# A change to a kernel

A Trainium2 kernel in raw Bass. Each change is traced through the code before it is run; then its result is given, and at the end why.

## The inputs

From the reference program:

~~~python
D_MODEL = 1024
BATCH = 1
SEQ = 1024
DEPTH = 2
N_MIXERS = 2
N_ATTN_LAYERS = (DEPTH + 1) // 2
N_POOL_LAYERS = DEPTH // 2
N_HEADS = 8
HEAD_DIM = D_MODEL // (2 * N_HEADS)
V_DIM = 2 * HEAD_DIM
QK_WIDTH = 2 * N_HEADS * HEAD_DIM
ROT_DIM = HEAD_DIM // 4
ROPE_THETA = 500000.0
Q_BLOCK = 128
SUBLN_EPS = 1e-5
POOL_WINDOWS = (2, 4, 8, 16)
N_POOL_GROUPS = len(POOL_WINDOWS)
POOL_GROUP_DIM = D_MODEL // N_POOL_GROUPS
N_GROUPS = 4
EXPERTS_PER_GROUP = 8
N_EXPERTS = N_GROUPS * EXPERTS_PER_GROUP
TOP_K = 2
D_EXPERT = D_MODEL // 2
MOE_BLOCK = 128
ROUTER_BIAS_SCALE = 0.01
DEEPNORM_ALPHA = (2 * DEPTH) ** 0.25
DEEPNORM_BETA = (8 * DEPTH) ** -0.25
LN_EPS = 1e-5
CHUNK = 64
EPS = 1e-6
ROPE_THETA_2 = 10000.0
RET_HEADS = 4
RET_HEAD_DIM = 64
RET_WIDTH = RET_HEADS * RET_HEAD_DIM
MLA_HEADS = 8
MLA_NOPE = 64
MLA_ROPE = 32
MLA_V = 64
MLA_WIDTH = MLA_HEADS * MLA_V
MLA_Q_RANK = 256
MLA_KV_RANK = 128
GLA_HEADS = 4
GLA_DK = 32
GLA_DV = 64
GLA_KWIDTH = GLA_HEADS * GLA_DK
def setup_inputs(seed=0):
    out = dict(first_inputs(seed))
    for name, value in second_inputs(seed + 1).items():
        if name != "x":
            out[name + "_2"] = value
    return out
def setup_inputs(seed=0):
    import zlib
    import numpy as np
    out = dict(_drawn_inputs(seed))
    spreads = {}
    factors = {'attn_lk1': 3.566,
     'attn_lq2': 4.2,
     'attn_sub_g': 4.379,
     'pool_scale': 6.112,
     'moe_b_grp_router': 6.973,
     'moe_b_exp_router': 5.045,
     'norm_w_2': 6.9,
     'ada_b_2': 2.87,
     'mla_q_norm_2': 8.0,
     'w_uq_2': 2.723,
     'mla_kv_norm_2': 8.0,
     'gla_b_g2_2': 8.0,
     'gla_norm_2': 8.0,
     'final_norm_2': 2.874}
    for name, (base, spread) in spreads.items():
        noise = np.random.default_rng([zlib.crc32(name.encode()), seed]).standard_normal(out[name].shape)
        drawn = base * np.exp(spread * noise) if base else spread * noise
        out[name] = jnp.asarray(drawn.astype(out[name].dtype))
    for name, factor in factors.items():
        out[name] = (out[name] * factor).astype(out[name].dtype)
    return out
~~~

## The kernel

This version passes the check below. Parts that the changes do not touch are left out, as marked.

~~~python
import math
from contextlib import ExitStack
import numpy as np
import concourse.bass as bass
from concourse import mybir
F32 = mybir.dt.float32
F32R = mybir.dt.float32r
I32 = mybir.dt.int32
F16 = mybir.dt.float16
ALU = mybir.AluOpType
ACT = mybir.ActivationFunctionType
AX = mybir.AxisListType
P = 128
SEQ = 1024
D = 1024
TILES = SEQ // P
KC = D // P
HALF = 512
# ... lines 19 to 31 left out
DE = D // 2
# ... lines 33 to 107 left out
    def sb(self, name, shape, dt=F32):
        return lined(self.nc, self.stack, f"{self.name}_{name}", shape, dt, self.name[:3] in ("qkv", "exp"))
    def ps(self, name, shape):
        return self.stack.enter_context(self.nc.psum_tensor(f"{self.name}_{name}", shape, F32))
    def sem(self, name):
        oldest = min(self.nc.free_semaphores, key=lambda n: (CLEARED.get(n, -1), n))
        s = self.nc.alloc_semaphore(f"{self.name}_{name}", num=oldest)
        self.sems.append(s)
        return s
# ... lines 117 to 122 left out
    def __init__(self, eng, sem, base=0):
        self.eng, self.sem, self.base, self.n = eng, sem, base, 0
# ... lines 125 to 183 left out
def part_hi(act, hi, src):
    return act.copy(hi, src)
def part_lo(dve, lo, src, hi):
    return dve.tensor_tensor(lo, src, hi.bitcast(F32), ALU.subtract)
def split_turn(t):
    return [2 * t - 2, 2 * t - 1] if 1 <= t <= TILES // 2 else []
class OutRows(Phase):
    EARLY = KC // 2
# ... lines 192 to 194 left out
    def __enter__(self):
        super().__enter__()
        self.raw_in = [self.sem(f"raw_in{k}") for k in range(KC)]
        return self
    def raw(self, weights, k):
        n = k % self.EARLY
        return (self.place if k < self.EARLY else weights.raw["gate"])[:, n * D:(n + 1) * D]
    def load(self, sp, weights, ks):
        for k in ks:
            sp.dma_start(self.raw(weights, k), self.src[k * P:(k + 1) * P, :]).then_inc(self.raw_in[k], 16)
    def load_early(self, sp):
        self.load(sp, None, range(self.EARLY))
class SplitRows:
    def __init__(self, ph, out_rows, weights, gain=None):
        self.rows, self.weights, self.gain = out_rows, weights, gain
        self.hi, self.lo = ph.sb("w_hi", [P, KC, D], F32R), ph.sb("w_lo", [P, KC, D], F32R)
        self.hi_ready, self.lo_ready = ph.sem("w_hi_ready"), ph.sem("w_lo_ready")
    def split_hi(self, act, k):
        act.wait_ge(self.rows.raw_in[k], 16)
        raw = self.rows.raw(self.weights, k)
        if self.gain is not None:
            act.activation(self.hi[:, k, :], raw, ACT.Copy, scale=self.gain).then_inc(self.hi_ready, 1)
        else:
            part_hi(act, self.hi[:, k, :], raw).then_inc(self.hi_ready, 1)
    def split_lo(self, dve, k):
        dve.wait_ge(self.hi_ready, k + 1)
        lo, raw, hi = self.lo[:, k, :], self.rows.raw(self.weights, k), self.hi[:, k, :]
        if self.gain is not None:
            dve.scalar_tensor_tensor(lo, raw, self.gain, hi.bitcast(F32), ALU.mult, ALU.subtract).then_inc(self.lo_ready, 1)
        else:
            part_lo(dve, lo, raw, hi).then_inc(self.lo_ready, 1)
# ... lines 226 to 235 left out
def phase_qkv(nc, K, x, w_qkv, qkv, early, y=None, positions=None, tabs=None):
    SLOTS = 4
    HH = HALF // HD
    with Phase(nc, "qkv") as ph:
        raw = early.raw()
# ... lines 241 to 248 left out
        tp_ready, x_hi, x_lo, w_hi, w_lo, acc_ready, acc_done, rope, row_done, zero_set, zeroed = (
            ph.sem(n) for n in ("tp_ready", "x_hi", "x_lo", "w_hi", "w_lo", "acc_ready", "acc_done",
                                "rope", "row_done", "zero_set", "zeroed"))
        x_in = [ph.sem(f"x_in{u}") for u in range(2)]
        raw_in = [ph.sem(f"raw_in{k}") for k in range(KC)]
# ... lines 254 to 265 left out
        with nc.Block() as block:
            @block.sync
            def _(sp):
                def load_raw(s, k):
                    if not (isinstance(s, int) and s == 0):
                        sp.wait_ge(w_lo, KC * s + (k + 1 - KC))
                        settle(sp)
                    sp.dma_start(raw[:, k, :], w_qkv[k * P:(k + 1) * P, bass.ds(columns(s), HALF)]).then_inc(raw_in[k], 16)
# ... lines 274 to 315 left out
                sp.wait_ge(w_lo, KC * NCHUNK)
# ... lines 317 to 331 left out
            def _(pe):
# ... lines 333 to 339 left out
                def chunk(s, u):
                    first = isinstance(s, int) and s == 0
                    if not first:
                        pe.wait_ge(w_lo, KC * s + KC)
                    for t in range(TILES):
# ... lines 345 to 349 left out
                        cols = slice(t * P, (t + 1) * P)
                        for k in range(KC):
                            if first and t == 0:
                                pe.wait_ge(w_lo, k + 1)
# ... lines 354 to 365 left out
            def _(act):
# ... lines 367 to 369 left out
                def x_his(i):
                    for b in range(2):
                        act.wait_ge(tp_ready, 2 * i + b + 1)
                        part_hi(act, xh[:, 4 * b:4 * b + 4, i * P:(i + 1) * P], tp[:, b, :, :]).then_inc(x_hi, 1)
                def w_his(s, u, k):
                    act.wait_ge(raw_in[k], 16 * s + 16)
                    part_hi(act, wh[:, u, k, :], raw[:, k, :]).then_inc(w_hi, 1)
# ... lines 377 to 397 left out
            def _(dve):
                dve.sem_inc(x_lo, 2)
                def x_los(i):
                    for b in range(2):
                        dve.wait_ge(x_hi, 2 * i + b + 1)
                        part = (slice(None), slice(4 * b, 4 * b + 4), slice(i * P, (i + 1) * P))
                        part_lo(dve, xl[part], tp[:, b, :, :], xh[part]).then_inc(x_lo, 1)
                def w_los(s, u, k):
                    dve.wait_ge(w_hi, KC * s + k + 1)
                    part_lo(dve, wl[:, u, k, :], raw[:, k, :], wh[:, u, k, :]).then_inc(w_lo, 1)
# ... lines 408 to 444 left out
class HeadAhead(Phase):
# ... lines 446 to 457 left out
    def raw(self):
# ... lines 459 to 477 left out
def phase_attention(nc, K, name, q, k, v, out, maps, dk, dv, mask, scale, totals, early, lam_parts=None, prefetch=None, out_rows=None):
# ... lines 479 to 488 left out
    def bank(n, use):
        return (len(USES) * n + USES.index(use)) % BANKS
# ... lines 491 to 498 left out
    with Phase(nc, name) as ph:
# ... lines 500 to 545 left out
        with nc.Block() as block:
# ... lines 547 to 591 left out
            def _(pe):
# ... lines 593 to 596 left out
                def taken(g):
# ... lines 598 to 603 left out
                    if use != "turn":
                        return t_copied, 3 * n + ("front", "back", "narrow").index(use) + 1
# ... lines 606 to 608 left out
                def bank_free(n, use):
                    what = taken(len(USES) * n + USES.index(use) - BANKS)
# ... lines 611 to 619 left out
                def scores(n, parts):
# ... lines 621 to 624 left out
                    for part in parts:
# ... lines 626 to 630 left out
                        if diff:
                            for c in range(0, cols, HALF):
                                w = min(HALF, cols - c)
                                for mp in range(maps):
                                    rows_ = slice(mp * dk, (mp + 1) * dk)
                                    last = nc.tensor.matmul(scores_of(n, part, mp)[:, c:c + w], qT[h % 2][rows_, i * P:(i + 1) * P],
                                                            kT[h % 2][rows_, c:c + w], start=True, stop=True)
                        else:
                            for a, b in pieces(n, part):
                                acc, tile = scores_of(n, part, 0)[:, a:b], slice(i * P, (i + 1) * P)
# ... lines 641 to 736 left out
            def _(act):
                def copy_k(at, part, h):
# ... lines 739 to 742 left out
                    else:
                        part_hi(act, half_of(kh, part, h), tp[0:dq, at, :, :]).then_inc(k_hi, 1)
# ... lines 745 to 747 left out
                def copy_t(n, use, at, count):
                    act.wait_ge(t_ready, 3 * n + ("front", "back", "narrow").index(use) + 1)
# ... lines 750 to 800 left out
            def _(dve):
                ch = Chain(dve, own)
                first_ch = Chain(dve, prefetch.dve_own) if prefetch else None
                def lo_k(at, part, h):
                    dve.wait_ge(k_hi, 2 * (h - 1) + part + 1)
                    part_lo(dve, half_of(kl, part, h), tp[0:dq, at, :, :], half_of(kh, part, h)).then_inc(k_copied, 1)
# ... lines 807 to 956 left out
def phase_out_norm(nc, K, name, mix, out_rows, h_in, g, b, w_gr, b_gr, w_er, b_er, h_out, logits, weights,
# ... lines 958 to 961 left out
    with Phase(nc, name) as ph:
# ... lines 963 to 986 left out
        with nc.Block() as block:
            @block.sync
            def _(sp):
# ... lines 990 to 1001 left out
                out_rows.load(sp, weights, range(OutRows.EARLY, KC))
# ... lines 1003 to 1023 left out
            def _(pe):
# ... lines 1025 to 1043 left out
                def products(i, c, k):
                    u, s = i % 2, slice(c * HALF, (c + 1) * HALF)
                    nc.tensor.matmul(acc[:, c, :], xh[:, u, k, :], w.hi[:, k, s], start=(k == 0), stop=False)
                    nc.tensor.matmul(acc[:, c, :], xh[:, u, k, :], w.lo[:, k, s], start=False, stop=False)
                    return nc.tensor.matmul(acc[:, c, :], xl[:, u, k, :], w.hi[:, k, s], start=False, stop=(k == KC - 1))
# ... lines 1049 to 1088 left out
            def _(act):
# ... lines 1090 to 1095 left out
                def x_his(i):
                    for bnk in range(2):
                        act.wait_ge(xp_ready, 2 * i + bnk + 1)
                        part_hi(act, xh[:, i % 2, 4 * bnk:4 * bnk + 4, :], xp[:, bnk, :, :]).then_inc(x_hi, 1)
# ... lines 1100 to 1108 left out
                for k in range(2):
                    w.split_hi(act, k)
                x_his(0)
                for k in range(2, 4):
                    w.split_hi(act, k)
                square(1)
                for k in range(4, KC):
                    w.split_hi(act, k)
# ... lines 1117 to 1126 left out
            def _(dve):
# ... lines 1128 to 1144 left out
                def x_los(i):
                    for bnk in range(2):
                        dve.wait_ge(x_hi, 2 * i + bnk + 1)
                        s = slice(4 * bnk, 4 * bnk + 4)
                        part_lo(dve, xl[:, i % 2, s, :], xp[:, bnk, :, :], xh[:, i % 2, s, :]).then_inc(x_lo, 1)
                def residual(i, c):
                    if c == 0:
                        dve.wait_ge(res_in, 16 * i + 16)
                    s = slice(c * HALF, (c + 1) * HALF)
# ... lines 1154 to 1171 left out
                w.split_lo(dve, 0)
                head_norm(0)
                w.split_lo(dve, 1)
                x_los(0)
                for k in range(2, 4):
                    w.split_lo(dve, k)
                head_sums(1)
                w.split_lo(dve, 4)
                head_norm(1)
                for k in range(5, KC):
                    w.split_lo(dve, k)
# ... lines 1183 to 1231 left out
        before, iota_h = ph.sb("before_h", [P, P], F16), ph.sb("iota_h", [P, P], F16)
# ... lines 1233 to 1373 left out
class ExpertWeights(Phase):
    NAMES = ("gate", "up", "down")
# ... lines 1376 to 1379 left out
    def __enter__(self):
        super().__enter__()
        self.raw = {n: self.sb(n, [P, KC * DE]) for n in self.NAMES}
# ... lines 1383 to 1385 left out
    def load_piece(self, sp, n, e, q):
# ... lines 1387 to 1389 left out
        sp.dma_start(self.raw[n][:, q * width:(q + 1) * width].rearrange("p (k n) -> p k n", k=rows_ // P),
# ... lines 1391 to 1394 left out
def phase_experts(nc, K, name, h, weights, tok_i, row_i, first_i, blk_i, pairs_i, y, prefetch=None):
# ... lines 1396 to 1398 left out
    with Phase(nc, name) as ph:
        hi, lo = ({n: ph.sb(f"{n}_{part}", [P, KC * DE], F32R) for n in weights.NAMES} for part in ("hi", "lo"))
# ... lines 1401 to 1414 left out
        w_hi, w_lo = ({n: ph.sem(f"{n}_{part}_ready") for n in weights.NAMES} for part in ("hi", "lo"))
# ... lines 1416 to 1421 left out
        def matrix(n, ks):
            return [part[n][:, :].rearrange("p (k n) -> p k n", k=ks) for part in (hi, lo)]
        with nc.Block() as block:
            @block.sync
            def _(sp):
                n = early_pairs(sp)
                def matrix_in(m, b):
                    e = sp.value_load(blk_i[0:1, b:b + 1] if isinstance(b, int) else blk_i[0:1, bass.ds(b, 1)],
                                      min_val=0, max_val=EXPERTS - 1)
                    for q in range(PIECES):
                        sp.wait_ge(w_lo[m], PIECES * b + (q + 1 - PIECES))
# ... lines 1433 to 1486 left out
            def _(pe):
                n = early_pairs(pe)
                x_parts = operand((xh, xl), KC, slice(None))
                h_parts = operand((hTh, hTl), FC, slice(None))
# ... lines 1491 to 1496 left out
                def gate(b):
                    pe.wait_ge(x_lo, 2 * b + 2)
                    pe.wait_ge(w_lo["gate"], PIECES * b + PIECES)
                    if not (isinstance(b, int) and b == 0):
                        pe.wait_ge(silu_done, b)
                    split_product(nc, gp[:, :], x_parts, operand(matrix("gate", KC), KC, slice(None))).then_inc(g_ready, 1)
                def up_product(b):
                    pe.wait_ge(w_lo["up"], PIECES * b + PIECES)
                    split_product(nc, up[:, :], x_parts, operand(matrix("up", KC), KC, slice(None))).then_inc(u_ready, 1)
# ... lines 1506 to 1510 left out
                def down(b):
                    pe.wait_ge(hT_lo, b + 1)
                    pe.wait_ge(w_lo["down"], PIECES * b + PIECES)
                    for c in range(2):
                        pe.wait_ge(y_done, 2 * b + (c + 1))
                        split_product(nc, yp[:, c, :], h_parts,
                                      operand(matrix("down", FC), FC, slice(c * HALF, (c + 1) * HALF))).then_inc(y_ready, 1)
# ... lines 1518 to 1540 left out
            def _(act):
# ... lines 1542 to 1544 left out
                def x_his(b):
                    for bnk in range(2):
                        act.wait_ge(tp_ready, 2 * b + (bnk + 1))
                        part_hi(act, xh[:, 4 * bnk:4 * bnk + 4, :], tp[:, bnk, :, :]).then_inc(x_hi, 1)
                def w_his(m, b):
                    for q in range(PIECES):
                        s = slice(q * PW, (q + 1) * PW)
                        act.wait_ge(weights.loaded[m][q], 16 * b + 16)
                        part_hi(act, hi[m][:, s], weights.raw[m][:, s]).then_inc(w_hi[m], 1)
# ... lines 1554 to 1558 left out
                def h_hi(b):
                    act.wait_ge(hp_ready, b + 1)
                    part_hi(act, hTh[:, :, :], hp[:, :, :]).then_inc(hT_hi, 1)
# ... lines 1562 to 1602 left out
            def _(dve):
                n = early_pairs(dve)
                def x_los(b):
                    for bnk in range(2):
                        dve.wait_ge(x_hi, 2 * b + (bnk + 1))
                        part_lo(dve, xl[:, 4 * bnk:4 * bnk + 4, :], tp[:, bnk, :, :], xh[:, 4 * bnk:4 * bnk + 4, :]).then_inc(x_lo, 1)
                def w_los(m, b):
                    for q in range(PIECES):
                        s = slice(q * PW, (q + 1) * PW)
                        dve.wait_ge(w_hi[m], PIECES * b + (q + 1))
                        part_lo(dve, lo[m][:, s], weights.raw[m][:, s], hi[m][:, s]).then_inc(w_lo[m], 1)
# ... lines 1614 to 1617 left out
                def h_lo(b):
                    dve.wait_ge(hT_hi, b + 1)
                    part_lo(dve, hTl[:, :, :], hp[:, :, :], hTh[:, :, :]).then_inc(hT_lo, 1)
# ... lines 1621 to 1660 left out
class Combine:
    YB = 3
    def __init__(self, ph, K, ahead, y, gates, dest_i, out, yin, r, hn, banks, diagonals, narrow=TILES):
        self.NARROW = narrow
        self.K, self.y, self.gates, self.dest_i, self.out = K, y, gates, dest_i, out
        self.ahead, self.gb, self.hin, self.small_in, self.h_in = ahead, ahead.gb, ahead.hin, ahead.small_in, ahead.h_in
# ... lines 1667 to 1712 left out
    def sums(self, nc, pe, i):
# ... lines 1714 to 1716 left out
        for c in range(2):
# ... lines 1718 to 1720 left out
            s = slice(c * HALF, (c + 1) * HALF)
# ... lines 1722 to 1724 left out
    def add(self, dve, ch, i):
# ... lines 1726 to 1731 left out
        for c in range(2):
            n = 2 * i + c
            s = slice(c * HALF, (c + 1) * HALF)
# ... lines 1735 to 1839 left out
def phase_combine_pool(nc, K, ahead, y, gates, dest_i, out, w_in, w_grp, ls, counts, mix, modulation, out_rows):
# ... lines 1841 to 1845 left out
    with Phase(nc, "pool") as ph:
# ... lines 1847 to 1880 left out
        with nc.Block() as block:
# ... lines 1882 to 1892 left out
            def _(sp):
                def load_w(g):
                    s = slice(g * PG, (g + 1) * PG)
# ... lines 1896 to 1902 left out
                for i in range(TILES):
                    if i + cb.HB < TILES:
                        cb.load(sp, i + cb.HB)
                    if i in W_LOADS:
                        load_w(NG - 1 - W_LOADS.index(i))
# ... lines 1908 to 2039 left out
            def _(dve):
# ... lines 2041 to 2048 left out
                def window(n):
# ... lines 2050 to 2054 left out
                    while step < POOL_WINDOWS[g]:
                        lo = 2 * step - 1
                        ch(dve.tensor_tensor(s[:, at % 2, lo:], src[:, lo:], src[:, lo - step:PADW + HALF - step], ALU.add))
# ... lines 2058 to 2099 left out
def phase_project(nc, K, name, x, w_in, q_norm, w_uq, kv_norm, w_ukv, mod, tabs, proj, mq, mk, mkv, head, experts=None):
# ... lines 2101 to 2107 left out
    with Phase(nc, name) as ph:
        raw = head.raw() if experts is None else ph.sb("raw", [P, KC, HALF])
# ... lines 2110 to 2145 left out
        (raw_in, mod_in, tab_in, small_in, x_sq, x_pow, h_ready, tp_ready, h_hi, h_lo, w_hi, w_lo, acc_ready, acc_done,
         row_done, ms_ready, lr_ready, lat_ready, lt_ready, latT_ready, lp_ready, lp_copied, mla_done,
         own, pool_own) = (ph.sem(n) for n in (
            "raw_in", "mod_in", "tab_in", "small_in", "x_sq", "x_pow", "h_ready", "tp_ready", "h_hi", "h_lo", "w_hi",
            "w_lo", "acc_ready", "acc_done", "row_done", "ms_ready", "lr_ready", "lat_ready", "lt_ready", "latT_ready",
# ... lines 2151 to 2166 left out
        with nc.Block() as block:
            @block.sync
            def _(sp):
                def load_raw(s):
                    if s > 0:
                        sp.wait_ge(w_lo, KC * s)
                    sp.dma_start(raw[:, :, 0:width(s)], w_in[:, PIECES[s][0]:PIECES[s][1]].rearrange("(k p) n -> p k n", p=P)).then_inc(raw_in, 16)
# ... lines 2174 to 2208 left out
                for s, t, n in steps:
# ... lines 2210 to 2227 left out
                    if s == NP - 2 and t == TILES - 1:
                        sp.wait_ge(w_lo, KC * NP)
# ... lines 2230 to 2265 left out
            def _(pe):
# ... lines 2267 to 2305 left out
                for s, t, n in steps:
# ... lines 2307 to 2311 left out
                    if t == 0:
                        pe.wait_ge(w_lo, KC * (s + 1))
# ... lines 2314 to 2331 left out
            def _(act):
# ... lines 2333 to 2346 left out
                def h_his(i):
                    for b in range(2):
                        act.wait_ge(tp_ready, 2 * i + b + 1)
                        part_hi(act, hh[:, 4 * b:4 * b + 4, i * P:(i + 1) * P], tp[:, b, :, :]).then_inc(h_hi, 1)
                def w_his(s, k):
                    act.wait_ge(raw_in, 16 * s + 16)
                    if cb is not None and s == 1:
                        act.wait_ge(cb.rp_ready, 2 * TILES)
                    part_hi(act, wh[s % 2][:, k, 0:width(s)], raw[:, k, 0:width(s)]).then_inc(w_hi, 1)
# ... lines 2356 to 2403 left out
            def _(dve):
# ... lines 2405 to 2411 left out
                def h_los(i):
                    for b in range(2):
                        dve.wait_ge(h_hi, 2 * i + b + 1)
                        part = (slice(None), slice(4 * b, 4 * b + 4), slice(i * P, (i + 1) * P))
                        part_lo(dve, hl[part], tp[:, b, :, :], hh[part]).then_inc(h_lo, 1)
                def w_los(s, k):
                    dve.wait_ge(w_hi, KC * s + k + 1)
                    part_lo(dve, wl[s % 2][:, k, 0:width(s)], raw[:, k, 0:width(s)], wh[s % 2][:, k, 0:width(s)]).then_inc(w_lo, 1)
# ... lines 2420 to 2510 left out
                        dve.wait_ge(tab_in, 16)
                        dve.wait_ge(small_in, 64)
                    dve.wait_ge(acc_done, n + 1 + AB)
                    if s == ROTATED:
                        retention_qk(t, row[:, n % SLOTS, :])
                    if s == LATENT:
                        latents(t, row[:, n % SLOTS, :])
                    dve.sem_inc(row_done, 1)
                    if s == NP - 1 and 3 <= t <= 4:
                        head.copy_q(dve, tp[:, t - 3], t - 3)
                    for k in split_at(s, t):
                        w_los(s + 1, k)
                    j = latent_tile(s, t)
                    if j is not None:
                        finish_mla(j)
def mla_columns(ap, base, step, width):
    return lambda h: ap[:, h * step + base:h * step + base + width].rearrange("(t p) c -> p t c", p=P)
def mla_attention(nc, K, name, mq, mk, mkv, out, totals, head, ahead):
    phase_attention(nc, K, name, mla_columns(mq, 0, MQ, MQ), mla_columns(mk, 0, MQ, MQ), mla_columns(mkv, NOPE, NOPE + MV, MV),
                    mla_columns(out, 0, MV, MV), 1, MQ, MV, K["chunked"], MQ ** -0.5, totals, head, prefetch=ahead)
class MixAhead(Phase):
    SEGS = (("rq", "rk"), ("rz", "rz"), ("mz", "gk"), ("gg", "gz"))
    RAWS = 5
# ... lines 2534 to 2540 stand in the diff
    def __enter__(self):
        super().__enter__()
# ... lines 2543 to 2550 stand in the diff
        self.zs = self.sb("zs", [P, 2, D])
        self.small_in, self.silu_done = self.sem("small_in"), self.sem("silu_done")
        self.row_in, self.vv_in = ([self.sem(f"{n}{b}") for b in range(2)] for n in ("row_in", "vv_in"))
        self.rkT, self.rqm = self.sb("rkT", [P, 2, 2, P]), self.sb("rqm", [P, 2, RH, P])
        self.rqw, self.rkw = self.sb("rqw", [P, 2, RH, P]), self.sb("rkw", [P, 2, RH * RD])
        self.gkT, self.gqm, self.ggT = self.sb("gkT", [P, 2, P]), self.sb("gqm", [P, 2, GH, P]), self.sb("ggT", [GRANK, 2, P])
        self.z, self.ab, self.mn, self.sg, self.la, self.cum = (self.sb(n, [P, P]) for n in ("z", "ab", "mn", "sg", "la", "cum"))
        self.few, self.elast = self.sb("few", [P, 8]), self.sb("elast", [P, 2, 2])
        self.last2 = self.few[:, 0:2]
        self.epos, self.eneg, self.el = (self.sb(n, [P, P]) for n in ("epos", "eneg", "el"))
        self.qpos, self.qneg = self.sb("qpos", [P, 2, GH, P]), self.sb("qneg", [P, GH, P])
        self.kneg, self.kpos, self.kwT = (self.sb(n, [P, P]) for n in ("kneg", "kpos", "kwT"))
        self.a_r = self.sb("a_r", [P, 2, RH, CH])
        (self.rqm_zero, self.t_ready, self.t_copied, self.rs_ready, self.ab_ready, self.sg_ready, self.cum_ready, self.exps_ready,
         self.q_past, self.q_ready, self.ar_ready, self.rqw_ready, self.rkw_ready, self.act_own, self.dve_own) = (
            self.sem(n) for n in ("rqm_zero", "t_ready", "t_copied", "rs_ready", "ab_ready", "sg_ready", "cum_ready", "exps_ready",
                                  "q_past", "q_ready", "ar_ready", "rqw_ready", "rkw_ready", "act_own", "dve_own"))
        return self
    def turn_front(self, nc, pe, K, bank, i):
        pe.wait_ge(self.row_in[i % 2], 16 * len(self.SEGS) * (i // 2 + 1))
        for n in range(4):
            last = nc.tensor.transpose(bank[:, n, :], self.row[:, i % 2, n * P:(n + 1) * P], K["ident"])
        last.then_inc(self.t_ready, 1)
# ... lines 2574 to 2577 left out
    def gate_and_retention(self, nc, bank, i):
        nc.tensor.matmul(bank[:, 3, :], self.g2[:, :], self.ggT[:, i % 2, :], start=True, stop=True)
        for p in range(2):
            for c in range(2):
                t = slice(c * CH, (c + 1) * CH)
# ... lines 2583 to 2585 left out
    def copy_front(self, act, bank, i):
        act.wait_ge(self.t_ready, 2 * i + 1)
        for h in range(2):
            r = slice(RD * h, RD * h + RD)
# ... lines 2590 to 2604 left out
    def exponents(self, act, i):
# ... lines 2606 to 2608 left out
        for c in range(2):
            t = slice(c * CH, (c + 1) * CH)
# ... lines 2611 to 2636 left out
        dve.tensor_tensor(self.qpos[:, i % 2], self.gqm[:, i % 2], self.over_heads(self.epos), ALU.mult).then_inc(self.q_past, 1)
    def other_operands(self, dve, ch, i):
        ch(dve.scalar_tensor_tensor(self.kpos[:, :], self.gkT[:, i % 2, :], GDK ** -0.5, self.epos[:, :], ALU.mult, ALU.mult))
        dve.tensor_tensor(self.qneg[:, :, :], self.gqm[:, i % 2], self.over_heads(self.eneg), ALU.mult).then_inc(self.q_ready, 1)
    def decayed_queries(self, pool, K, i):
        pool.wait_ge(self.t_copied, 2 * i + 1)
        pool.tensor_tensor(self.rqw[:, i % 2].rearrange("p (a b) c -> p a b c", a=2),
                           self.rqm[:, i % 2].rearrange("p (a b) c -> p a b c", a=2),
                           K["rqw"].rearrange("p (a c) -> p a c", a=2).unsqueeze(2).to_broadcast([P, 2, 2, P]),
                           ALU.mult).then_inc(self.rqw_ready, 1)
    def decayed_keys(self, pool, K, i):
        pool.tensor_tensor(self.rkw[:, i % 2, :].rearrange("p (h c) -> p h c", h=RH), self.col(i, "rk").rearrange("p (h c) -> p h c", h=RH),
                           K["rkw"].unsqueeze(2).to_broadcast([P, RH, RD]), ALU.mult).then_inc(self.rkw_ready, 1)
    def first_on_pe(self, nc, pe, K, bank, n):
        for i, at in enumerate(self.FIRST):
            if n == at:
                if i > 0:
                    pe.wait_ge(self.ar_ready, i)
                self.turn_front(nc, pe, K, bank, i)
            if n == at + 1:
                pe.wait_ge(self.t_copied, 2 * i + 1)
                self.turn_back(nc, K, bank, i)
            if n == at + 2:
                pe.wait_ge(self.t_copied, 2 * i + 2)
# ... lines 2661 to 2675 stand in the diff
                    act.wait_ge(self.rqm_zero, 1)
                self.copy_front(act, bank, i)
            if n == at + 1:
                self.copy_back(act, K, bank, i)
            if n == at + 3:
                self.softplus(act, i)
# ... lines 2682 to 2690 stand in the diff
                self.retention_scores(dve, K, bank, i)
            if n == at + 4:
                self.gate_sums(dve, K, ch, i)
            if n == at + 6 and i == 0:
                self.past_operands(dve, ch, i)
            if n == at + 7 and i == 0:
                self.other_operands(dve, ch, i)
    def first_on_pool(self, pool, K):
        pool.memset(self.rqm[:, :, :, :], 0.0).then_inc(self.rqm_zero, 1)
        pool.wait_ge(self.rqm_zero, 1)
        for i in range(2):
            self.decayed_queries(pool, K, i)
            self.decayed_keys(pool, K, i)
# ... lines 2704 to 2711 stand in the diff
            c0, c1 = COLS[a][0], COLS[b][1]
            sp.dma_start(self.row[:, i % 2, at:at + c1 - c0], self.proj[i * P:(i + 1) * P, c0:c1]).then_inc(self.row_in[i % 2], 16)
            at += c1 - c0
    def col(self, i, name):
        at = 0
        for a, b in self.SEGS:
            if COLS[a][0] <= COLS[name][0] < COLS[b][1]:
                at += COLS[name][0] - COLS[a][0]
                return self.row[:, i % 2, at:at + COLS[name][1] - COLS[name][0]]
            at += COLS[b][1] - COLS[a][0]
    def silus(self, act, i):
        act.wait_ge(self.row_in[i % 2], 16 * len(self.SEGS) * (i // 2 + 1))
        for c, at in (("rz", 0), ("gz", 256), ("mz", HALF)):
            z = self.col(i, c)
            last = act.activation(self.zs[:, i % 2, at:at + z.shape[-1]], z, ACT.Silu)
        last.then_inc(self.silu_done, 1)
    def load_vv(self, sp, i):
        for n, c in enumerate(("rv", "gv")):
            sp.dma_start(self.vv[:, i % 2, n, :], self.proj[i * P:(i + 1) * P, COLS[c][0]:COLS[c][1]]).then_inc(self.vv_in[i % 2], 16)
    def load_first(self, nc, sp):
        for n in range(2):
            self.load_w(sp, n)
        sp.dma_start(self.g2[:, :], self.w_g2).then_inc(self.small_in, 16)
        with nc.allow_non_contiguous_dma(reason="one bias per partition"):
            sp.dma_start(self.bg[:, :], self.b_g2.rearrange("o (p a) -> p (o a)", a=1)).then_inc(self.small_in, 16)
        sp.dma_start(self.gn[:, :], self.gla_norm.partition_broadcast(P)).then_inc(self.small_in, 16)
        for i in range(2):
            self.load_row(sp, i)
            self.load_vv(sp, i)
def phase_mix_out(nc, K, name, ahead, mla_o, x, mod, final_norm, out, spare):
    T = TILES
    final = final_norm is not None
    SEGS = ahead.SEGS
    at, col_at = 0, {}
    for a, b in SEGS:
        for c, (c0, c1) in COLS.items():
            if COLS[a][0] <= c0 and c1 <= COLS[b][1]:
                col_at[c] = (at + c0 - COLS[a][0], at + c1 - COLS[a][0])
        at += COLS[b][1] - COLS[a][0]
    assert at == ahead.ROW
    SMALL = 48
# ... lines 2753 to 2759 stand in the diff
        mo = spare[:, 2 * D:2 * D + 2 * MH * MV].rearrange("p (u c) -> p u c", u=2)
        rqw, rkw, few, elast = ahead.rqw, ahead.rkw, ahead.few, ahead.elast
        qpos, qneg, kneg, kpos, kwT = ahead.qpos, ahead.qneg, ahead.kneg, ahead.kpos, ahead.kwT
        t_copied, rs_ready, q_past, q_ready = ahead.t_copied, ahead.rs_ready, ahead.q_past, ahead.q_ready
        ar_ready, rqw_ready, rkw_ready = ahead.ar_ready, ahead.rqw_ready, ahead.rkw_ready
        kw = ph.sb("kw", [P, P])
        a_r, a_g = ahead.a_r, ph.sb("a_g", [P, GH, CH])
        past = ph.sb("past", [P, GH, CH], I32)
        s_r, s_g = ph.sb("s_r", [P, 3, 2, P]), ph.sb("s_g", [P, 3, 256])
        o, osq = ph.sb("o", [P, 8, 64]), ph.sb("osq", [P, 8, 64])
        ms, rs, half = ph.sb("ms", [P, 8]), ph.sb("rs", [P, 8]), ph.sb("half", [P, 8])
        zs, silu_done, mixed = ahead.zs, ahead.silu_done, ph.sb("mixed", [P, 2, D])
        mh, ml = ([ph.sb(n, [P, KC, P], F32R), ahead.mixed_split[:, k]] for k, n in enumerate(("mh", "ml")))
        xr, xn = [spare[:, 3 * D:4 * D], raw[:, 4, :]], ph.sb("xn", [P, 2, D])
        if final:
            fn, junk = spare[:, 0:D], spare[:, D:2 * D]
            fs, fr = few[:, 2:4], few[:, 4:5]
        tA, tB, sc, pf = (ph.ps(n, [P, 4, P]) for n in ("tA", "tB", "sc", "pf"))
        u = [ph.ps(f"u{c}", [P, HALF]) for c in range(2)]
        acc = [ph.ps(f"acc{c}", [P, HALF]) for c in range(2)]
        (gate_loaded, kwt_ready,
         kw_ready, gs_ready, ag_ready, u_ready, s_ready, o_ready, sq_ready, o_copied, ms_ready, rms_ready, osz_ready,
         mix_ready, mo_ready, mt_ready, mt_hi, mt_lo, acc_ready, x_part, x_added, sums_ready, fs_ready, fr_ready, xn_ready,
         zg_ready, set_up, own) = (ph.sem(n) for n in (
            "gate_loaded", "kwt_ready", "kw_ready", "gs_ready", "ag_ready", "u_ready", "s_ready", "o_ready",
            "sq_ready", "o_copied", "ms_ready", "rms_ready", "osz_ready", "mix_ready", "mo_ready", "mt_ready", "mt_hi", "mt_lo",
            "acc_ready", "x_part", "x_added", "sums_ready", "fs_ready", "fr_ready", "xn_ready",
            "zg_ready", "set_up", "own"))
        mo_in, x_in, stored = ([ph.sem(f"{n}{b}") for b in range(2)] for n in ("mo_in", "x_in", "stored"))
        def col(i, n):
            return row[:, i % 2, col_at[n][0]:col_at[n][1]]
        def has(i):
            return 0 <= i < T
        def chunk(c):
            return slice(c * CH, (c + 1) * CH)
        with nc.Block() as block:
            @block.sync
            def _(sp):
                def load_row(i):
                    sp.wait_ge(ahead.t_ready, 2 * (i - 2) + 2)
                    sp.wait_ge(rkw_ready, i - 1)
                    sp.wait_ge(silu_done, i - 1)
                    ahead.load_row(sp, i)
                def load_mo(i):
                    sp.dma_start(mo[:, i % 2, :], rows(mla_o, i)).then_inc(mo_in[i % 2], 16)
                def load_values(i):
                    sp.wait_ge(o_ready, i - 1)
                    sp.wait_ge(mo_ready, i - 1)
                    ahead.load_vv(sp, i)
# ... lines 2809 to 2815 stand in the diff
                def store(i):
                    sp.wait_ge(xn_ready, i + 1)
                    sp.dma_start(rows(out, i), xn[:, i % 2, :]).then_inc(stored[i % 2], 16)
                load_row(2)
                load_mo(0)
                load_mo(1)
                sp.dma_start(gate[:, :], mod[2:3, :].partition_broadcast(P)).then_inc(gate_loaded, 16)
                if final:
                    sp.dma_start(fn[:, :], final_norm.partition_broadcast(P)).then_inc(gate_loaded, 16)
                load_x(0)
                late = 2 if final else 1
                for i in range(T):
                    if has(i + 3):
                        load_row(i + 3)
                    if has(i + 2):
                        load_values(i + 2)
                    if i > 0:
                        load_x(i)
                    if has(i - late):
                        store(i - late)
                for i in range(T - late, T):
                    store(i)
                for b in range(2):
# ... lines 2839 to 2880 left out
            def _(pe):
# ... lines 2882 to 2903 left out
                def updates(i):
# ... lines 2905 to 2909 left out
                    for p in range(2):
                        s = slice(p * P, (p + 1) * P)
# ... lines 2912 to 2918 left out
                def outputs(i):
# ... lines 2920 to 2930 left out
                              s_g[:, (2 * i + c) % 3, h * GDV:(h + 1) * GDV], start=False, stop=False)
                    for n, a_ in enumerate((a_r[:, i % 2], a_g)):
                        for h in range(4):
                            for c in range(2):
                                t, s = chunk(c), slice(h * 64, (h + 1) * 64)
                                last = M(u[c][t, n * 256 + h * 64:n * 256 + (h + 1) * 64], a_[t, h, :], vv[t, i % 2, n, s], start=False,
                                         stop=(n == 1 and h == 3))
                    last.then_inc(o_ready, 1)
                def mixed_transposes(i):
                    pe.wait_ge(mo_ready, i + 1)
                    pe.wait_ge(mix_ready, i + 1)
                    for b, bank in enumerate((tA, tB)):
                        if has(i + 2):
                            pe.wait_ge(t_copied, 2 * (i + 2) + b + 1)
                        elif i > 0:
                            pe.wait_ge(mt_lo, 2 * (i - 1) + b + 1)
                        for k in range(4):
                            last = Tr(bank[:, k, :], mixed[:, i % 2, (4 * b + k) * P:(4 * b + k + 1) * P], K["ident"])
                        last.then_inc(mt_ready, 1)
                def project(i, c, chunks=range(KC)):
                    if chunks[0] == 0:
                        pe.wait_ge(mt_lo, 2 * i + 2)
                        if i > 0:
                            pe.wait_ge(x_part, 2 * (i - 1) + c + 1)
# ... lines 2955 to 2961 stand in the diff
                    if chunks[-1] == KC - 1:
                        last.then_inc(acc_ready, 1)
                gla_scores(0)
                updates(0)
                keep_warm(nc, K, acc[1][:, :], 4)
                outputs(0)
                gla_scores(1)
                open_tile(2)
                keep_warm(nc, K, acc[1][:, :], 2)
                updates(1)
                gate_and_retention(2)
                mixed_transposes(0)
                for i in range(1, T):
                    outputs(i)
                    if has(i - 2):
                        project(i - 2, 1, range(5, KC))
                    project(i - 1, 0)
                    if has(i + 2):
                        open_tile(i + 2)
                    project(i - 1, 1, range(4))
                    if has(i + 1):
                        gla_scores(i + 1)
                    project(i - 1, 1, range(4, 5))
                    if has(i + 1):
                        updates(i + 1)
                    mixed_transposes(i)
                    if has(i + 2):
                        gate_and_retention(i + 2)
                project(T - 2, 1, range(5, KC))
                project(T - 1, 0)
                project(T - 1, 1)
                if not final:
                    keep_warm(nc, K, tA[:, :, :].rearrange("p a b -> p (a b)"), 3)
            @block.scalar
            def _(act):
                act.wait_ge(set_up, 3)
                def copies(i):
                    act.wait_ge(rs_ready, i - 1)
                    act.wait_ge(rqw_ready, i - 1)
                    act.wait_ge(q_ready, i - 1)
                    ahead.copy_front(act, tA, i)
# ... lines 3003 to 3009 stand in the diff
                        act.wait_ge(mt_ready, 2 * i + b + 1)
                        part_hi(act, mh[i % 2][:, 4 * b:4 * b + 4, :], bank[:, :, :]).then_inc(mt_hi, 1)
                def take_outputs(i):
                    act.wait_ge(o_ready, i + 1)
                    if i > 0:
                        act.wait_ge(mix_ready, i)
                    for c in range(2):
                        sq = act.activation(osq[chunk(c), :, :], u[c][chunk(c), :].rearrange("p (h c) -> p h c", h=8), ACT.Square)
                    sq.then_inc(sq_ready, 1)
                    for c in range(2):
                        cp = act.copy(o[chunk(c), :, :], u[c][chunk(c), :].rearrange("p (h c) -> p h c", h=8))
                    cp.then_inc(o_copied, 1)
                def silus(i):
                    act.wait_ge(osz_ready, i - 1)
                    act.wait_ge(mo_ready, i - 1)
                    ahead.silus(act, i)
                def row_sums(i):
                    act.wait_ge(x_added, 2 * i + 2)
# ... lines 3028 to 3034 stand in the diff
                silus(2)
                for i in range(1, T + 2):
                    if has(i - 1):
                        mixed_his(i - 1)
                    if has(i + 1):
                        ahead.softplus(act, i + 1)
                    if has(i):
                        take_outputs(i)
                    if has(i + 1):
                        ahead.exponents(act, i + 1)
                    if final and has(i - 2):
                        row_sums(i - 2)
                    if has(i + 2):
                        copies(i + 2)
                        silus(i + 2)
            @block.vector
            def _(dve):
                ch = Chain(dve, own)
                def mixed_lo(i, b):
                    dve.wait_ge(mt_hi, 2 * i + b + 1)
                    part_lo(dve, ml[i % 2][:, 4 * b:4 * b + 4, :], (tA, tB)[b][:, :, :], mh[i % 2][:, 4 * b:4 * b + 4, :]).then_inc(mt_lo, 1)
                def retention_scores(i):
                    dve.wait_ge(o_ready, i - 1)
                    ahead.retention_scores(dve, K, sc, i)
# ... lines 3059 to 3101 left out
                def residual(i, c):
# ... lines 3103 to 3106 left out
                    s = slice(c * HALF, (c + 1) * HALF)
# ... lines 3108 to 3123 left out
                def split_lo(n):
                    ahead.split_lo(dve, w_lo[n], w_hi[n], n)
# ... lines 3126 to 3128 left out
                split_lo(4)
# ... lines 3130 to 3132 left out
                split_lo(5)
                states(1)
                normalized(0)
                for n in range(6, KC):
                    split_lo(n)
# ... lines 3138 to 3167 left out
def program(nc, A, consts, out):
# ... lines 3169 to 3175 left out
    with ExitStack() as stack:
# ... lines 3177 to 3184 left out
        def moe_layer(K, l, out_rows, h_in, h_mid, prefetch, totals=None, sub_g=None):
            r = slice(l, l + 1)
# ... lines 3187 to 3205 left out
        def layer1(K, rows1):
            def project(l, src, head, experts=None):
                r = slice(l, l + 1)
                phase_project(nc, K, f"project{l}", src, A["w_in_2"][l], A["mla_q_norm_2"][r, :], A["w_uq_2"][l],
                              A["mla_kv_norm_2"][r, :], A["w_ukv_2"][l], mods[l], tabs, proj, mq, mk, mkv, head, experts)
            def mixers(l, src, dst, head, final_norm=None):
                r = slice(l, l + 1)
# ... lines 3213 to 3250 left out
~~~

## The check

Each version is built for the chip and then run in the instruction-level simulator with its race detector on. The run must end, and the outputs must be finite and agree with the reference within bounds. A version can fail by a data race, a semaphore race, a deadlock, NaN or inf, wrong values, a read of memory that it has not written, or a refusal by the build. The simulator fills memory that was never written with NaN and refuses most reads of bytes that still belong to an earlier tile.

## Change 1, to the kernel above

~~~diff
--- before.py
+++ after.py
@@ -2534,7 +2534,7 @@
     ROW = sum(COLS[b][1] - COLS[a][0] for a, b in SEGS)
     W_CHUNK = (0, 1, 6, 7, 2, 3, 4, 5)
     FIRST = (16, 24)
-    SPLIT = (5, 8, 11, 14)
+    EARLY, HALVES = 4, (3, 4, 5, 6, 7, 8, 9, 10)
     def __init__(self, nc, name, proj, w_g2, b_g2, gla_norm, w_out):
         super().__init__(nc, name)
         self.proj, self.w_g2, self.b_g2, self.gla_norm, self.w_out = proj, w_g2, b_g2, gla_norm, w_out
@@ -2543,8 +2543,9 @@
         with self.nc.sbuf_tensor(f"{self.name}_mixed_split", [P, 2, KC, P], F32R) as self.mixed_split:
             pass
         self.raw = self.sb("raw", [P, self.RAWS, D])
+        self.early_in = [self.sem(f"early_in{n}") for n in range(self.EARLY)]
         self.raw_in, self.w_hi_ready, self.w_lo_ready = (self.sem(n) for n in ("raw_in", "w_hi_ready", "w_lo_ready"))
-        self.w_hi, self.w_lo = (self.sb(n, [P, len(self.SPLIT), D], F32R) for n in ("w_hi", "w_lo"))
+        self.w_hi, self.w_lo = (self.sb(n, [P, self.EARLY, D], F32R) for n in ("w_hi", "w_lo"))
         self.g2, self.bg, self.gn = self.sb("g2", [GRANK, P]), self.sb("bg", [P, 1]), self.sb("gn", [P, GDV])
         self.row = self.sb("row", [P, 2, self.ROW])
         self.vv = self.sb("vv", [P, 2, 2, 256])
@@ -2661,15 +2662,22 @@
                 pe.wait_ge(self.small_in, 48)
                 self.gate_and_retention(nc, bank, i)
     def split_hi(self, act, hi, n):
-        act.wait_ge(self.raw_in, 16 * max(n + 1, self.RAWS if n >= len(self.SPLIT) else 0) if n < self.RAWS else 16 * KC)
-        part_hi(act, hi, self.raw[:, n % self.RAWS, :]).then_inc(self.w_hi_ready, 1)
+        act.wait_ge(self.raw_in, 16 * (KC - self.EARLY))
+        part_hi(act, hi, self.raw[:, n % self.RAWS, :]).then_inc(self.w_hi_ready, 2)
     def split_lo(self, dve, lo, hi, n):
-        dve.wait_ge(self.w_hi_ready, n + 1)
-        part_lo(dve, lo, self.raw[:, n % self.RAWS, :], hi).then_inc(self.w_lo_ready, 1)
+        dve.wait_ge(self.w_hi_ready, 2 * n + 2)
+        part_lo(dve, lo, self.raw[:, n % self.RAWS, :], hi).then_inc(self.w_lo_ready, 2)
+    def split_half_hi(self, act, m):
+        n, s = m // 2, slice(m % 2 * HALF, (m % 2 + 1) * HALF)
+        act.wait_ge(self.early_in[n], 16)
+        part_hi(act, self.w_hi[:, n, s], self.raw[:, n % self.RAWS, s]).then_inc(self.w_hi_ready, 1)
+    def split_half_lo(self, dve, m):
+        n, s = m // 2, slice(m % 2 * HALF, (m % 2 + 1) * HALF)
+        dve.wait_ge(self.w_hi_ready, m + 1)
+        part_lo(dve, self.w_lo[:, n, s], self.raw[:, n % self.RAWS, s], self.w_hi[:, n, s]).then_inc(self.w_lo_ready, 1)
     def first_on_act(self, act, K, bank, n):
-        if n in self.SPLIT:
-            k = self.SPLIT.index(n)
-            self.split_hi(act, self.w_hi[:, k, :], k)
+        if n in self.HALVES:
+            self.split_half_hi(act, self.HALVES.index(n))
         for i, at in enumerate(self.FIRST):
             if n == at:
                 if i == 0:
@@ -2682,9 +2690,8 @@
             if n == at + 5:
                 self.exponents(act, i)
     def first_on_dve(self, dve, ch, K, bank, n):
-        if n in self.SPLIT:
-            k = self.SPLIT.index(n)
-            self.split_lo(dve, self.w_lo[:, k, :], self.w_hi[:, k, :], k)
+        if n in self.HALVES:
+            self.split_half_lo(dve, self.HALVES.index(n))
         for i, at in enumerate(self.FIRST):
             if n == at + 2:
                 self.gate_in(dve, ch, bank, i)
@@ -2704,8 +2711,8 @@
     def load_w(self, sp, n):
         k = self.W_CHUNK[n]
         if n >= self.RAWS:
-            sp.wait_ge(self.w_lo_ready, n - self.RAWS + 1)
-        sp.dma_start(self.raw[:, n % self.RAWS, :], self.w_out[k * P:(k + 1) * P, :]).then_inc(self.raw_in, 16)
+            sp.wait_ge(self.w_lo_ready, 2 * (n - self.RAWS + 1))
+        sp.dma_start(self.raw[:, n % self.RAWS, :], self.w_out[k * P:(k + 1) * P, :]).then_inc(self.early_in[n] if n < self.EARLY else self.raw_in, 16)
     def load_row(self, sp, i):
         at = 0
         for a, b in self.SEGS:
@@ -2753,7 +2760,7 @@
     raw, g2, bg, gn, row, vv = ahead.raw, ahead.g2, ahead.bg, ahead.gn, ahead.row, ahead.vv
     small_in, row_in, vv_in, raw_in = ahead.small_in, ahead.row_in, ahead.vv_in, ahead.raw_in
     with Phase(nc, name) as ph:
-        late_hi, late_lo = (ph.sb(n, [P, KC - len(ahead.SPLIT), D], F32R) for n in ("w_hi", "w_lo"))
+        late_hi, late_lo = (ph.sb(n, [P, KC - ahead.EARLY, D], F32R) for n in ("w_hi", "w_lo"))
         w_hi, w_lo = ([t[:, n, :] for t in pair for n in range(t.shape[1])] for pair in ((ahead.w_hi, late_hi), (ahead.w_lo, late_lo)))
         w_lo_ready = ahead.w_lo_ready
         gate = ph.sb("gate", [P, D])
@@ -2809,7 +2816,7 @@
                     load_mo(i)
                 def load_x(i):
                     if i == 1:
-                        sp.wait_ge(w_lo_ready, ahead.RAWS)
+                        sp.wait_ge(w_lo_ready, 2 * ahead.RAWS)
                     if i >= 2:
                         sp.wait_ge(x_added, 2 * (i - 1))
                     sp.dma_start(xr[i % 2], rows(x, i)).then_inc(x_in[i % 2], 16)
@@ -2955,7 +2962,7 @@
                     s = slice(c * HALF, (c + 1) * HALF)
                     for n in chunks:
                         if i == 0 and c == 0:
-                            pe.wait_ge(w_lo_ready, n + 1)
+                            pe.wait_ge(w_lo_ready, 2 * n + 2)
                         M(acc[c][:, :], mh[i % 2][:, n, :], w_hi[n][:, s], start=(n == 0), stop=False)
                         M(acc[c][:, :], mh[i % 2][:, n, :], w_lo[n][:, s], start=False, stop=False)
                         last = M(acc[c][:, :], ml[i % 2][:, n, :], w_hi[n][:, s], start=False, stop=(n == KC - 1))
@@ -3003,7 +3010,7 @@
                     ahead.copy_back(act, K, tB, i)
                 def mixed_his(i):
                     if i == 1:
-                        act.wait_ge(w_lo_ready, KC)
+                        act.wait_ge(w_lo_ready, 2 * KC)
                     if i >= 2:
                         act.wait_ge(acc_ready, 2 * (i - 1))
                     for b, bank in enumerate((tA, tB)):
@@ -3028,7 +3035,7 @@
                     if i > 0:
                         act.wait_ge(fs_ready, i)
                     act.activation(junk[:, :], xn[:, i % 2, :], ACT.Square, accum_out=fs[:, 0:1]).then_inc(sums_ready, 1)
-                for n in range(len(ahead.SPLIT), KC):
+                for n in range(ahead.EARLY, KC):
                     ahead.split_hi(act, w_hi[n], n)
                 take_outputs(0)
                 copies(2)
~~~

### Trace

1. The diff, hunk by hunk.
- H1: `SPLIT = (5, 8, 11, 14)` becomes `EARLY = 4` and `HALVES = (3, ..., 10)`: eight half splits in place of four whole ones.
- H2: four new semaphores `early_in0..3`; `w_hi`, `w_lo` keep shape [128, 4, 1024].
- H3: `split_hi` waits `raw_in >= 16 * (KC - EARLY)` = 64 and adds 2 to `w_hi_ready`; `split_lo` waits `2n + 2` and adds 2 to `w_lo_ready`; new `split_half_hi` and `split_half_lo`, each adding 1; `first_on_act` calls the halves.
- H4: `first_on_dve` calls `split_half_lo`.
- H5: `load_w` waits `w_lo_ready >= 2 * (n - RAWS + 1)`; chunks 0..3 increment `early_in[n]`, chunks 4..7 `raw_in`.
- H6: `late_hi`, `late_lo` stay [128, 4, 1024].
- H7 to H9: waits on `w_lo_ready` doubled in `load_x`, `project`, `mixed_his`.
- H10: the late loop runs n = 4..7.

2. Early loads. `load_w(n)` writes `raw[:, n % 5, :]`. For n = 0..3 each DMA adds 16 to its own `early_in[n]`, one DMA per semaphore. `split_half_hi` waits `early_in[m // 2] >= 16`. The Trainium skill, "DMA: Bandwidth & Descriptors", states that only the full 16 means the data landed, and advises one semaphore per slot in flight. That holds here. `load_first` issues n = 0, 1. The lines that issue `load_w(2..7)` are left out.

3. Can the earlier turns deadlock? Chunk 2 is now needed at turn 7 (m = 4), formerly at turn 11; chunk 3 at turn 9, formerly at 14. The loads with n < 5 have no wait inside `load_w`. A hang needs the SP queue to wait, ahead of `load_w(2)` or `load_w(3)`, on attention work later than turn 7 or 9. Those SP lines are left out; the printed lines show no such wait.

4. Half splits run by hand.
- Turn 3: m = 0, n = 0, columns 0:512. ACT waits `early_in0`, writes `w_hi[:, 0, 0:512]`, `w_hi_ready` = 1. DVE waits 1, `w_lo_ready` = 1.
- Turn 4: m = 1, n = 0, columns 512:1024; both counts reach 2.
- Turn 7: m = 4, n = 2, columns 0:512; counts 5.
- Turn 10: m = 7, n = 3, columns 512:1024; counts 8.
All 4 × 1024 columns of `w_hi` and `w_lo` are written. The last call is at turn 10, below the old 14 and `FIRST` = 16, so the loop reaches it.

5. Is each early wait met by one definite increment? `w_hi_ready` is raised only by ACT, in steps of 1 here, and `w_lo_ready` only by DVE. The wait `m + 1` is met by exactly the m-th half copy. DVE reads `raw` without waiting on `early_in`; the chain DMA, ACT copy, `w_hi_ready` orders that read after the load.

6. Neighbours on the engines. The two halves of a chunk write disjoint columns of `w_hi` and `w_lo`. ACT writing `w_hi[:, n, 512:1024]` while DVE reads `w_hi[:, n, 0:512]` touches different bytes; both only read `raw`. Operands are SBUF, all start at partition 0, offset 2048 bytes is 4-byte aligned, dtypes are those of `part_hi` and `part_lo`. No PSUM bank is involved. DVE at turn n waits on ACT's copy of turn n, which itself waits only on a DMA and on ACT's earlier program; the place of the hooks inside a turn is left out.

7. Is it safe to write `w_hi` from turn 3 instead of 5, and chunk 1 from turn 5 instead of 8? `w_hi` and `w_lo` come from `self.sb` in `__enter__`, tensors of their own for the life of the phase; only `mixed_split` is released at once. The printed lines show no other user of those bytes during attention. No read of an unwritten byte arises.

8. `raw_in` total. Chunks 4, 5, 6, 7 add 16 each: 64. The old rule waited 80 for n = 4 (five loads) and 128 for n = 5..7. The new wait of 64 is the full count of the four loads, so no partial sum of DMAs sharing the semaphore can be mistaken for it. The old intermediate waits of 16, 32, 48, 64 on a shared semaphore are gone.

9. Does `split_hi(4)`, now waiting for chunks 5..7, close a cycle? `load_w(5)` waits `w_lo_ready >= 2`, `load_w(6)` 4, `load_w(7)` 6. All three are reached by turns 4, 6, 8 of attention, before any late split. In the passing code `split_hi(5)` waited for all eight loads directly behind `split_hi(4)` in the same loop. The change holds back `split_hi(4)` and so `split_lo(4)`, with what stands behind them. A cycle needs `load_w(5..7)` to sit behind a wait on those. The printed SP block of `phase_mix_out` holds no `load_w`, so they are issued ahead of `load_row(2)` and `load_x(1)`, in an earlier phase whose waits cannot need the late splits. No cycle follows.

10. Slot reuse. Chunk 5 overwrites slot 0: wait 2 covers m = 0, 1 on DVE, each of which waited on its ACT copy. Chunk 6 overwrites slot 1: wait 4 covers m = 2, 3. Chunk 7 overwrites slot 2: wait 6 covers m = 4, 5. Every reader of the slot has completed before the DMA is issued.

11. Late splits. `w_hi_ready` enters at 8. n = 4 gives 10, n = 5 gives 12, n = 7 gives 16. `split_lo(n)` waits `2n + 2` = 10, 12, 14, 16: exact values, none falling inside a step of 2. `w_lo_ready` runs 10, 12, 14, 16 likewise.

12. Is an increment of 2 on a compute instruction legal? The Trainium skill, "Trainium Kernel Development and Optimization", says compute semaphores increment by 1 and DMA ones by 16. The kernel has `dve.sem_inc(x_lo, 2)`, which is a sequencer operation and proves nothing for `then_inc(..., 2)`. Whether the build refuses the latter, the Trainium skill does not say, and no printed line shows a refusal. This remains a residual risk.

13. Consumers. `project` waits `2n + 2`: 2 for n = 0 (both halves), 8 for n = 3, 16 for n = 7. `load_x(1)` writes `xr[1] = raw[:, 4, :]` and waits 10, the end of `split_lo(4)`, the last reader of slot 4. `mixed_his(1)` waits 16, all splits done. Each matches the old meaning at twice the count. Other waits on these semaphores in the omitted lines, if any, cannot be checked.

14. Resources. SBUF shapes are unchanged. Four more semaphores are held through attention and the mix phase; the total in use cannot be formed from the printed lines, against 256 per core. `self.sem` appends them to `self.sems`, the list the phase keeps for all its semaphores.

15. Weighing. No fault was found in the printed lines. The values are unchanged, since the same elementwise split is applied in halves. The riskiest new access is the overwrite of `raw` slots 0..2 by chunks 5..7, closed by `sp.wait_ge(self.w_lo_ready, 2 * (n - self.RAWS + 1))`. Remaining risks, in order: a refusal of the increment by 2 or for lack of semaphores, then a deadlock through unseen SP ordering. The forecast is a pass.

Verdict before the run: it passes the check (chance of passing: 80 in 100).

### Result

The version passed the check. It also gave the right result on a Trainium2 chip.

## Why change 1 passed

A near version failed with a semaphore race:

~~~text
SemaphoreRace: SP (I-15220) increments semaphore 151:ahead0_raw_in from 64 to 80 and is not ordered after Activation (I-16892)'s wait for it >= 64, which can be met by SP (I-15212) (incremented it to 64) and also by this update: on hardware the wait may pass after either.
~~~

From that version to this one:

~~~diff
--- before.py
+++ after.py
@@ -2544,4 +2544,5 @@
             pass
         self.raw = self.sb("raw", [P, self.RAWS, D])
+        self.early_in = [self.sem(f"early_in{n}") for n in range(self.EARLY)]
         self.raw_in, self.w_hi_ready, self.w_lo_ready = (self.sem(n) for n in ("raw_in", "w_hi_ready", "w_lo_ready"))
         self.w_hi, self.w_lo = (self.sb(n, [P, self.EARLY, D], F32R) for n in ("w_hi", "w_lo"))
@@ -2662,5 +2663,5 @@
                 self.gate_and_retention(nc, bank, i)
     def split_hi(self, act, hi, n):
-        act.wait_ge(self.raw_in, 16 * max(n + 1, self.RAWS if n >= self.EARLY else 0) if n < self.RAWS else 16 * KC)
+        act.wait_ge(self.raw_in, 16 * (KC - self.EARLY))
         part_hi(act, hi, self.raw[:, n % self.RAWS, :]).then_inc(self.w_hi_ready, 2)
     def split_lo(self, dve, lo, hi, n):
@@ -2669,5 +2670,5 @@
     def split_half_hi(self, act, m):
         n, s = m // 2, slice(m % 2 * HALF, (m % 2 + 1) * HALF)
-        act.wait_ge(self.raw_in, 16 * (n + 1))
+        act.wait_ge(self.early_in[n], 16)
         part_hi(act, self.w_hi[:, n, s], self.raw[:, n % self.RAWS, s]).then_inc(self.w_hi_ready, 1)
     def split_half_lo(self, dve, m):
@@ -2712,5 +2713,5 @@
         if n >= self.RAWS:
             sp.wait_ge(self.w_lo_ready, 2 * (n - self.RAWS + 1))
-        sp.dma_start(self.raw[:, n % self.RAWS, :], self.w_out[k * P:(k + 1) * P, :]).then_inc(self.raw_in, 16)
+        sp.dma_start(self.raw[:, n % self.RAWS, :], self.w_out[k * P:(k + 1) * P, :]).then_inc(self.early_in[n] if n < self.EARLY else self.raw_in, 16)
     def load_row(self, sp, i):
         at = 0
~~~

The weakest place was the wait for the `w_out` chunks loaded into `raw`. In the near version all eight loads add 16 to `raw_in`, and `split_half_hi` waits `16 * (n + 1)`: 64 for chunk 3 (m = 6, 7). The message names an ACT wait for >= 64 (I-16892), an SP increment to 64 (I-15212) and one from 64 to 80 (I-15220): by count likely the loads of chunks 3 and 4. `load_w` waits only `if n >= self.RAWS`, so chunk 4 has no wait tying it to that split.

The rule comes from the message and from the Trainium skill, "DMA: Bandwidth & Descriptors": with two DMAs in flight on one semaphore, the later one's early engine completions can fill the count before the earlier has landed.

This version closes it with `act.wait_ge(self.early_in[n], 16)`, one DMA per semaphore, and `16 * (KC - self.EARLY)` = 64, the full total of chunks 4 to 7.

The original kernel also waited 64 on the shared `raw_in`. No printed line protects it; likely lines that are left out do, at the later turns of `SPLIT` (not run).

The trace in hindsight. Step 15 misplaced the risk: it named the overwrite of `raw` slots 0..2, which the old code already guarded in the same way, as the riskiest new access, while the near version failed at the load waits. Steps 2 and 8 decided it: one DMA per `early_in[n]`, and 64 as the full count of four loads on `raw_in`. The counts 8, then 10 to 16, and the waits 2, 4, 6 recount correctly.

Steps 3 and 6 rested on left-out attention lines, step 9 on an inference about where `load_w(5..7)` is issued, step 7 on no unseen user of `w_hi`, steps 13 and 14 on unseen waits and totals.

The result settles the open doubts: the build accepts `then_inc(..., 2)` on ACT and DVE instructions, four more semaphores fit, and no deadlock occurred. The chip run gave the right result with them.

To carry over. When a change moves the consumers of DMA loads to earlier turns, check every wait on a semaphore shared by several DMAs: a wait below the full total is safe if each later DMA is ordered after it or after the completion of the DMAs that it counts. One semaphore per load, or a wait for the full total, removes the ambiguity.
